# A change to a kernel

A Trainium2 kernel in raw Bass. Each change is traced through the code before it is run; then its result is given, and at the end why.

## The inputs

From the reference program:

~~~python
D_MODEL = 1024
BATCH = 1
SEQ = 128
DEPTH = 2
DEC_BATCH = 1
DEC_SEQ = 512
PAST_LEN = 128
GRID_W = 64
HEAD_DIM = 64
N_HEADS = 8
N_KV_HEADS = 2
GROUP = N_HEADS // N_KV_HEADS
ATTN_W = N_HEADS * HEAD_DIM
KV_W = N_KV_HEADS * HEAD_DIM
WINDOW = 128
BLOCK = 128
HY_W = 512
FILT_EMB = 33
FILT_BANDS = (FILT_EMB - 1) // 2
FILT_HIDDEN = 64
D_FF = 2816
CONV_W = 3
ROPE_BASE = 10000.0
LN_EPS = 1e-5
DEEPNORM_ALPHA = (2 * DEPTH) ** 0.25
DEEPNORM_BETA = (8 * DEPTH) ** -0.25
IN_COLS = ATTN_W + 2 * KV_W + 3 * HY_W + 2 * D_MODEL
SPLITS = [ATTN_W, ATTN_W + KV_W, ATTN_W + 2 * KV_W, ATTN_W + 2 * KV_W + 3 * HY_W,
          ATTN_W + 2 * KV_W + 3 * HY_W + D_MODEL]
kernel_name = 'hybrid_dit_swa_hyena_deepnorm_step'
~~~

The reference program's inputs, by name, type and shape:

~~~text
x_prompt: float32 [1, 128, 1024]
x_sample: float32 [1, 512, 1024]
cache_k: float32 [1, 2, 128, 2, 64]
cache_v: float32 [1, 2, 128, 2, 64]
c: float32 [1, 1024]
c_ctx: float32 [1024]
w_ada: float32 [2, 1024, 6144]
b_ada: float32 [2, 6144]
w_in: float32 [2, 1024, 4352]
attn_sink: float32 [2, 8]
hy_conv_w: float32 [2, 3, 1536]
hy_conv_b: float32 [2, 1536]
filt_w1: float32 [2, 33, 64]
filt_b1: float32 [2, 64]
filt_freq1: float32 [2, 64]
filt_w2: float32 [2, 64, 64]
filt_b2: float32 [2, 64]
filt_freq2: float32 [2, 64]
filt_w3: float32 [2, 64, 1024]
hy_bias: float32 [2, 512]
w_pa: float32 [2, 512, 1024]
w_pb: float32 [2, 512, 1024]
w_out: float32 [2, 1024, 1024]
ln1_g: float32 [2, 1024]
ln1_b: float32 [2, 1024]
w_up: float32 [2, 1024, 5632]
ffn_conv_w: float32 [2, 3, 2816]
ffn_conv_b: float32 [2, 2816]
w_down: float32 [2, 2816, 1024]
ln2_g: float32 [2, 1024]
ln2_b: float32 [2, 1024]
~~~

## The kernel

This version passes the check below. Parts that the changes do not touch are left out, as marked.

~~~python
import math
from contextlib import ExitStack
import numpy as np
import concourse.bass as bass
from concourse import mybir
F32 = mybir.dt.float32
F32R = mybir.dt.float32r
BF16 = mybir.dt.bfloat16
ACT = mybir.ActivationFunctionType
ALU = mybir.AluOpType
P = 128
D_MODEL, DEPTH = 1024, 2
SEQ, DEC_SEQ, PAST = 128, 512, 128
HD, NH, NKV = 64, 8, 2
HY_W, D_FF = 512, 2816
ALPHA = (2 * DEPTH) ** 0.25
LN_EPS = 1e-5
KD = D_MODEL // P
# ... lines 19 to 25 left out
NHY = HY_W // P
# ... lines 27 to 50 left out
def stream():
    order = [(0, "pre", 0), (0, "pre", 1)] + [(0, "ada", s) for s in (6, 4, 7, 5)]
    for layer in range(DEPTH):
# ... lines 54 to 70 left out
assert not _due and DEPTH == 2
# ... lines 72 to 80 left out
PAIRS = 5
# ... lines 82 to 87 left out
KV_SPACE = 3 * HY_W + 16
# ... lines 89 to 102 left out
)
CREDIT = dict(w_split=2, down_mm=2, m_ready=1)
H_FFN, H_NEXT = 2 * KD, 4 * KD
def proj_i(m, c):
    return m + 1 if m < EARLY else EARLY + 2 * (m - EARLY) + c + 1
def half(h):
    return slice(HALF * h, HALF * (h + 1))
def groups(h):
    return ((0, C0, C0 + SEQ), (1, L0, HALF)) if h == 0 else ((1, HALF, ROW - 1),)
def out_i(m, h):
    return 2 * m + 1 + h if m < 4 else m + 5 + 4 * h
def down_i(hf, m, h):
    return 16 * hf + (2 * m + 1 + h if hf == 0 or m < 6 else m + 7 + 2 * h)
def sq_i(w, m, h):
    if w == 0:
        return m + 1 + (4 * h if m >= 4 else 0)
    return 12 + m + 1 + (2 * h if m >= 6 else 0)
def sum_i(w, m, h):
    if w == 0:
        return m + (3 * h if m >= 4 else 0)
    return 9 + m + (h if m >= 6 else 0)
class Counts:
    def __init__(self, order):
        self.order = order
        self.layer, self.n = 0, {}
    def start(self, layer):
        self.layer = layer
    def raised(self, event):
        self.n[event] = self.n.get(event, 0) + 1
        return 1
    def slot_of(self, g):
        return (self.layer * NG + g) % 2
    def due(self, event, n):
        return self.layer * EVENTS[event] + CREDIT.get(event, 0) + n
    def prev(self, event, n):
        return (self.layer - 1) * EVENTS[event] + CREDIT.get(event, 0) + n
    def now(self, event):
        return CREDIT.get(event, 0) + self.n[event]
    def end(self):
        for e, n in self.n.items():
            assert e == self.order or n == DEPTH * EVENTS[e], (e, n, EVENTS[e])
def _program(nc, A):
    st = ExitStack()
    sem = {n: st.enter_context(nc.semaphore(n)) for n in EVENTS}
# ... lines 147 to 153 stand in the diff
    def sb(name, shape, dt=F32, where=st):
        return where.enter_context(nc.sbuf_tensor(name, shape, dt))
    x = sb("x", [P, KD, ROW])
    raw = [sb(f"w_raw{i}", [P, CHUNK]) for i in range(2)]
    whi = [sb(f"w_hi{i}", [P, CHUNK], F32R) for i in range(2)]
    wlo = [sb(f"w_lo{i}", [P, CHUNK], F32R) for i in range(2)]
    par = sb("par", [P, -(-NPAR // 16) * 16])
    ident = sb("ident", [P, P])
    rot = sb("rot", [P, P])
    ones = sb("ones", [P, P])
    mask = sb("mask", [P, 5 * P], BF16)
    cs = sb("cs", [P, KD, 2])
    mod = sb("mod", [P, 48, 2])
    small = sb("small", [P, 128])
    crow = sb("cond_by_row", [P, 2, D_MODEL])
    with ExitStack() as s:
        mask_in = sb("mask_in", [P, 5 * P], F32, s)
        turns = sb("sine_turns", [P, HY_W], F32, s)
    with ExitStack() as s:
        trig = sb("trig", [P, 2, DEC_SEQ], F32, s)
    with ExitStack() as s:
        prod = sb("prod", [P, 2, HY_W], F32, s)
    with ExitStack() as s:
        hsrc = sb("h_src_rows", [P, 2, ROW], F32, s)
    gates = sb("gates", [P, 2, ROW])
    with ExitStack() as s:
        win = sb("windows", [P, 10, HY_W], F32, s)
        w3 = sb("w3", [P, DEPTH, 2 * HY_W], F32, s)
        ssum = sb("filter_sums", [P, 4, HY_W], F32, s)
        fprod = sb("filter_prod", [P, 2, HY_W], F32, s)
    with ExitStack() as s:
        vhi = sb("v_hi", [P, 10, HY_W], F32R, s)
        vlo = sb("v_lo", [P, 10, HY_W], F32R, s)
    hhi = sb("h_hi", [P, KD, ROW], F32R)
    hlo = sb("h_lo", [P, KD, ROW], F32R)
    with ExitStack() as s:
        with ExitStack() as s2:
            q = sb("q", [P, 4, ROW], F32, s2)
        ath = sb("attn_hi", [P, 4, ROW], F32R, s)
        with ExitStack() as s2:
            k = sb("k", [P, 1, ROW], F32, s2)
            vtok = sb("v_tok", [P, NB, P], F32, s2)
            kcT = sb("kcT", [P, P], F32, s2)
            kout = sb("k_out", [P, P], F32, s2)
        with ExitStack() as s2:
            us = sb("u_spec", [P, 2, HY_W], F32, s2)
            uctx = sb("u_context", [P, HY_W], F32, s2)
        sb("k_v_space", [P, KV_SPACE], F32, s)
        atl = sb("attn_lo", [P, 4, ROW], F32R, s)
        x0c = sb("x0c", [P, NHY, ROW], F32, s)
        xu = sb("xu", [P, NHY, ROW], F32, s)
        with ExitStack() as s2:
            sc = sb("scores", [P, NH, 4 * P], F32, s2)
            pt = sb("p_t", [P, 2, 4 * P], F32, s2)
            osb = sb("o_sb", [P, 4 * P], F32, s2)
            zt = sb("z_rows", [P, 2, ROW], F32, s2)
            ca = sb("z_acc", [P, 2, ROW], F32, s2)
            pt_third = sb("p_t_third", [P, 4 * P], F32, s2)
        with ExitStack() as s2:
            hyh = sb("hy_hi", [P, NHY, ROW], F32R, s2)
            hyl = sb("hy_lo", [P, NHY, ROW], F32R, s2)
        with ExitStack() as s2:
            sb("first_spectra_space", [P, 2, 2, HY_W], F32, s2)
            v_first = sb("v_first", [P, 3, 2, HY_W], F32R, s2)
        with ExitStack() as s2:
            gsp = sb("g_spec", [P, 3, 2, HY_W], F32, s2)
            yhi = sb("y_hi", [P, 2, 2, HY_W], F32R, s2)
            ylo = sb("y_lo", [P, 2, 2, HY_W], F32R, s2)
# ... lines 222 to 227 stand in the diff
        with ExitStack() as s2:
            mlb = sb("merged_lo_end", [P, 2, ROW], F32R, s2)
        sb("k_v_space2", [P, KV_SPACE], F32, s)
        with ExitStack() as s2:
            m2_mid = sb("mean_squares", [P, ROW], F32, s2)
        sb("attn_lo_space", [P, 4 * ROW], F32, s)
        mhi = sb("merged_hi", [P, KD, ROW], F32R, s)
        sb("hy_space", [P, 8 * ROW], F32, s)
        mla = sb("merged_lo", [P, KD - 2, ROW], F32R, s)
    with ExitStack() as s:
        sums = sb("sums", [P, 2, ROW], F32, s)
        sq = sb("squares", [P, 2, ROW], F32, s)
        acth = sb("act_hi", [P, FH, ROW], F32R, s)
        actl = sb("act_lo", [P, FH, ROW], F32R, s)
        gz = sb("gate_rows", [P, 2, ROW], F32, s)
        ga = sb("gate_acc", [P, 2, ROW], F32, s)
        m2_last = sb("mean_squares_end", [P, ROW], F32, s)
    with ExitStack() as s:
        ada_home = [None] * ADA_EARLY
        for c in range(2):
            sb(f"ada_space{c}", [P, 2, HY_W], F32, s)
            ada_home[2 + c] = sb(f"ada_early{2 + c}", [P, CHUNK], F32, s)
            ada_home[c] = sb(f"ada_early{c}", [P, CHUNK], F32, s)
    with ExitStack() as s:
        vhi0 = sb("filter_hi", [P, 10, HY_W], F32R, s)
        vlo0 = sb("filter_lo", [P, 10, HY_W], F32R, s)
        gst = sb("g_rows_out", [P, PAIRS, 2, HY_W], F32, s)
        rows0 = sb("mod_rows_first", [P, 2 * D_MODEL], F32, s)
        h1T = sb("h1T", [P, NT], F32, s)
# ... lines 257 to 263 stand in the diff
        w2 = sb("w2", [P, P], F32, s)
        mlpv = sb("mlp_vec", [P, 4], F32, s)
        freq = sb("sine_turns_freq", [P, 2], F32, s)
    g_kept = nc.dram_tensor("g_kept", (DEPTH, P, PAIRS, 2, HY_W), F32, kind="Internal").ap()
    def mlo(d):
        return mla[:, d, :] if d < KD - 2 else mlb[:, d - KD + 2, :]
    gp = st.enter_context(nc.psum_tensor("gemm_psum", [P, 4, 512], F32))
    ax = st.enter_context(nc.psum_tensor("aux_psum", [P, 4, 512], F32))
    def pair(i):
        return gp[:, 2 * (i % 2):2 * (i % 2) + 2, 0:HALF]
    p_t = lambda n: pt_third if n % 3 == 2 else pt[:, n % 3, :]
    pt_bank = lambda n: ax[:, (0, 1, 3)[n % 3], :]
    ut_bank = lambda b: gp[:, b, :] if b < 2 else ax[:, (3, 0, 1)[b - 2], :]
    ot_bank = lambda b: gp[:, 2, :] if b + 1 < NB else ax[:, 2, :]
    spec_bank = lambda r: ax[:, r, :] if r < 2 else gp[:, r % 4, :]
    ROPE_ORDER = [4, 0, 1, 2, 3]
    mlp_bank = lambda lay, n: ax[:, 3 * lay + n, :] if 3 * lay + n < 4 else gp[:, 3 * lay + n - 2, :]
    def two(row):
        return row.rearrange("p (a b) -> p a b", a=2)
    def tok(b):
        at = C0 if b == 0 else L0 + P * (b - 1)
        return slice(at, at + P)
    def u_cols(b):
        at = L0 + 2 * P * ((b - 1) // 2) + (b - 1) % 2
        return CTX if b == 0 else slice(at, at + 2 * P - 1, 2)
    f32 = lambda ap: ap.bitcast(F32)
    AG1, AG2 = small[:, 64:64 + 2 * KD], small[:, 64 + 2 * KD:64 + 4 * KD]
    scf = sc[:, :, :].rearrange("p a b -> p (a b)")
    vrow = scf[:, 0:ROW]
    parc = lambda name, i: par[:, PAR[name] + i:PAR[name] + i + 1]
    cache_k = par[:, PAR["cache_k"]:PAR["cache_k"] + P]
    cache_v = par[:, PAR["cache_v"]:PAR["cache_v"] + P]
    TILES, last_read, n_of = [], [], {}
    for g, (kind, i) in enumerate(GEMM):
        for c in range(1 if kind == "proj" and i < EARLY else
                       {"F": 0, "I": 0, "pa": 0, "k": 1, "v": 1, "down": 1}.get(kind, 2)):
            TILES.append((g, c))
            n = n_of[kind] = n_of.get(kind, 0) + 1
            last_read.append({
                "q": ("qkv_out", n + 4), "k": ("qkv_out", 9), "v": ("qkv_out", 10), "z": ("z_acc", n),
                "gate": ("gate_out", n), "proj": ("proj_out", n), "out": ("out_out", out_i(n - 1, 1)),
                "up": (("up_acc", (n + 1) // 2 + 2), ("up_out", n // 2))[c],
                "down": ("down_out", down_i((n - 1) // KD, (n - 1) % KD, 1))}[kind])
    n_of, chunk_done = {}, []
# ... lines 308 to 341 left out
    GSP_PAIRS = [0, 3, 4, 1, 2]
# ... lines 343 to 352 left out
    def _(sp):
# ... lines 354 to 360 left out
        for n, (L, what, i) in enumerate(STREAM):
# ... lines 362 to 365 left out
            if n >= 2:
# ... lines 367 to 371 left out
                elif before[1] == "ada":
                    sp.wait_ge(sem["ada_t"], 4 * (ADA_LATER.index((before[0], before[2])) + 1))
# ... lines 374 to 392 left out
    def _(pe):
# ... lines 394 to 417 left out
        def filter_rows(l, n0, n1):
            for n in range(n0, n1):
# ... lines 420 to 423 left out
                mm(ax[:, i % 4, :], h2T[:, at:at + P], w3[:, l, HY_W * (n % 2):HY_W * (n % 2 + 1)],
                   start=True, stop=True).then_inc(sem["filt_mm"], 1)
        def g_spectrum(l, pair_):
            places, s = G_V[pair_], PRE_SLOT[0 if pair_ < 3 else 1]
            at = GSP_PAIRS.index(pair_)
            pe.wait_ge(sem["gs_ready"], 10 * l + (2, 6, 6, 10, 10)[at])
            for o in range(2):
                r = 10 * l + 2 * at + o
                if r >= LATE_ROWS + 2:
                    pe.wait_ge(sem["gsp_late"], r - 1 - LATE_ROWS)
                elif r >= 2:
                    pe.wait_ge(sem["gsp_out"], r - 1)
# ... lines 436 to 441 left out
                last.then_inc(sem["gsp_mm"], 1)
# ... lines 443 to 475 left out
        for pair_ in GSP_PAIRS[1:]:
# ... lines 477 to 480 left out
        def tile(g, c, blocks, off, moving, event, ready=None):
            t = TILES.index((g, c))
# ... lines 483 to 496 left out
        def tile_half(g, c, blocks, off, moving, event, hf, ready=None):
            t, s = TILES.index((g, c)), slot_of(g)
# ... lines 499 to 506 left out
        def tile_both(g, c, blocks, off, moving, event, ready=None):
            t = TILES.index((g, c))
# ... lines 509 to 545 left out
        def both(g, moving, event, ready, each=False):
            t0, s = TILES.index((g, 0)), slot_of(g)
# ... lines 548 to 562 left out
        def z_half(g, hf):
            t, s = TILES.index((g, 0)), slot_of(g)
# ... lines 565 to 573 left out
        def h_gemm(g, tiles, event, fresh=False):
            first = HALVED.index(g) + 1 if g in HALVED else 0
# ... lines 576 to 675 left out
        for L in range(DEPTH):
            lane.start(L)
            def q_free(hf, p_):
                if L == 0 and hf == 0:
                    pe.wait_ge(sem["gsp_late"], 5 + p_)
# ... lines 681 to 747 left out
            pe.wait_ge(sem["ut_out"], due("ut_out", 5))
# ... lines 749 to 778 left out
            for pair_ in range(1, PAIRS):
                inverse(pair_, slot_of(gI), pair_ == 1, pair_ == PAIRS - 1)
# ... lines 781 to 843 left out
    def _(act):
# ... lines 845 to 865 left out
        def filter_hi(l, n0, n1):
            for n in range(n0, n1):
                src = ssum[:, 0, :] if n == 0 else dreg[:, (n - 1) % 2, :] if n < 6 else fprod[:, n % 2, :]
                act.wait_ge(sem["gs_src"], 10 * l + n + 1)
                if l:
                    act.wait_ge(sem["gsp_mm"], GS_FREE[n])
                elif n >= 2:
                    act.wait_ge(sem["ada_mm"], 2 if n < 6 else 4)
                run(vhi0[:, GS_V[n], :], src, ACT.Copy).then_inc(sem["gs_hi"], 1)
        def g_rows(l, r0, r1):
            for r in range(r0, r1):
                pair_ = GSP_PAIRS[r // 2]
                act.wait_ge(sem["gsp_mm"], 10 * l + r + 1)
                if l and r == 0:
                    act.wait_ge(sem["g_spill"], 16 * PAIRS)
                run(gst[:, pair_, r % 2, :], gp[:, 2 + r % 2, :], ACT.Copy).then_inc(sem["gsp_out"], 1)
# ... lines 882 to 911 left out
        def split(g):
# ... lines 913 to 921 left out
            else:
                act.wait_ge(sem["gsp_mm"], (16, 20)[g])
            run(whi[s][:, 0:n], raw[st_ % 2][:, 0:n], ACT.Copy).then_inc(sem["w_hi"], raised("w_hi"))
        def split_halves(g):
# ... lines 926 to 933 left out
            else:
                act.wait_ge(sem["gsp_mm"], (16, 20)[g])
# ... lines 936 to 997 left out
        for L in range(DEPTH):
# ... lines 999 to 1028 left out
            if L == 0:
                act.wait_ge(sem["g_spill"], 16 * PAIRS * DEPTH)
# ... lines 1031 to 1074 left out
                run(ureg[:, b - 1, :] if b else uctx[:, :], ut_bank(b), ACT.Copy).then_inc(sem["ut_out"], raised("ut_out"))
# ... lines 1076 to 1097 left out
            for p_ in range(PAIRS):
# ... lines 1099 to 1130 left out
            for m in range(KD):
# ... lines 1132 to 1134 left out
                for c in range(2):
                    act.wait_ge(sem["gate_mm"], due("gate_mm", 2 * m + c + 1))
                    act.wait_ge(sem["m_ready"], due("m_ready", m)) if m else act.wait_ge(sem["hg_ready"], due("hg_ready", KD))
                    t = TILES.index((g, c))
# ... lines 1139 to 1155 left out
            for d in range(KD):
                act.wait_ge(sem["ln_norm"], due("ln_norm", d + 1))
                h_make(H_FFN, 0, d, SH2, SC2)
                if d in (1, 2, 4, 5):
                    square(0, (4, 5, 6, 7)[(1, 2, 4, 5).index(d)], 1)
# ... lines 1161 to 1176 left out
            for hf in range(2):
                for j in range(0 if hf else 2, FH):
# ... lines 1179 to 1184 left out
                    up_gate(jj, pair(TILES.index((g, 0))), two(gz[:, jj % 2, :]), two(ga[:, jj % 2, :]))
# ... lines 1186 to 1194 left out
            if L + 1 < DEPTH:
# ... lines 1196 to 1198 left out
            if L + 1 < DEPTH:
# ... lines 1200 to 1237 left out
    def _(dve):
# ... lines 1239 to 1245 left out
        def sine_arg(lay, n):
# ... lines 1247 to 1249 left out
            TS(arg, mlp_bank(lay, n)[:, 0:b - a], mlpv[:, 2 * lay:2 * lay + 1], freq[:, lay:lay + 1],
               ALU.add, ALU.mult).then_inc(sem["mlp_order"], 1)
            n_ord[0] += 1
            dve.wait_ge(sem["mlp_order"], n_ord[0])
            TS(turn, arg, MAGIC, -MAGIC, ALU.add, ALU.add).then_inc(sem["mlp_order"], 1)
            n_ord[0] += 1
            dve.wait_ge(sem["mlp_order"], n_ord[0])
            TT(arg, arg, turn, ALU.subtract).then_inc(sem["mlp_arg"], 1)
        def pre_split(i):
            n, w, s = STEP[(0, "pre", i)], (F0_BLOCKS, F1_BLOCKS)[i] * P, PRE_SLOT[i]
            dve.wait_ge(sem["pre_hi"], n + 1)
            TT(wlo[s][:, 0:w], raw[n % 2][:, 0:w], f32(whi[s][:, 0:w]), ALU.subtract).then_inc(sem["pre_split"], 1)
        def filter_lo(l, n, src):
            v = GS_V[n]
            dve.wait_ge(sem["gs_hi"], 10 * l + n + 1)
            TT(vlo0[:, v, :], src, f32(vhi0[:, v, :]), ALU.subtract).then_inc(sem["gs_ready"], 1)
        b_ada = lambda v, j0=0, j1=KD: par[:, PAR["b_ada"] + KD * v + j0:PAR["b_ada"] + KD * v + j1]
        def modulation(v, sums_, bias):
            STT(mod[:, KD * v:KD * (v + 1), :], sums_.rearrange("p (j g) -> p j g", g=2),
                float(v in (1, 4)), bias.unsqueeze(2).to_broadcast([P, KD, 2]), ALU.add, ALU.add).then_inc(sem["mod_done"], raised("mod_done"))
        def ada_t(to, c):
            n = STEP[(to, "ada", c)]
            k_ = 4 * ADA_LATER.index((to, c))
            dve.wait_ge(sem[f"raw{n % 2}"], 16 * (n // 2 + 1))
            for t in (2 * c, 2 * c + 1):
                for gr in range(2):
                    first = to == 0 and c < ADA_FIRST
                    if k_ >= 2 - first:
                        dve.wait_ge(sem["ada_t"], k_ - 1 + first)
                    k_ += 1
                    late = to and t >= G2
                    dst = small[:, 2 * (t - G2) + gr:2 * (t - G2) + gr + 1] if late else mod[:, t, gr:gr + 1]
                    V.tensor_tensor_reduce(out=ada_out[:, :] if first else
                                           ax[:, 2 * gr:2 * gr + 2, :].rearrange("p a b -> p (a b)"),
                                           in0=raw[n % 2][:, D_MODEL * (t % 2):D_MODEL * (t % 2 + 1)],
                                           in1=crow[:, gr, :], scale=1.0, scalar=0.0, op0=ALU.mult,
                                           op1=ALU.add, accum_out=dst).then_inc(sem["ada_t"], 1)
                if t % KD == KD - 1 and to == 0 and c >= ADA_FIRST:
                    dve.wait_ge(sem["ada_t"], k_)
                    modulation(t // KD, mod[:, t + 1 - KD:t + 1, :].rearrange("p j g -> p (j g)"), b_ada(t // KD))
        def first_modulation():
            dve.wait_ge(sem["params_in"], 16)
            dve.wait_ge(sem["col_mm"], 2 * ADA_ROWS)
            modulation(0, gp[:, 0, 0:2 * KD], b_ada(0))
            split_at = 2 * ADA_ROWS - KD
            pairs = lambda j0, j1: b_ada(1, j0, j1).unsqueeze(2).to_broadcast([P, j1 - j0, 2])
            STT(mod[:, KD:KD + split_at, :], gp[:, 0, 2 * KD:4 * ADA_ROWS].rearrange("p (j g) -> p j g", g=2), 1.0,
                pairs(0, split_at), ALU.add, ALU.add).then_inc(sem["mlp_order"], 1)
            n_ord[0] += 1
            dve.wait_ge(sem["ada_t"], 4 * (ADA_FIRST - ADA_ROWS))
            late = mod[:, KD + split_at:2 * KD, :]
            dve.wait_ge(sem["mlp_order"], n_ord[0])
            STT(late, late, 1.0, pairs(split_at, KD), ALU.add, ALU.add).then_inc(sem["mod_done"], raised("mod_done"))
        def filter_blocks(l):
            for m in range(5):
                if m:
                    dve.wait_ge(sem["gs_src"], 10 * l + m + 1)
                elif l:
                    dve.wait_ge(sem["gs_ready"], 10)
                for n in (2 * m, 2 * m + 1):
                    i = 10 * l + n
                    dve.wait_ge(sem["filt_mm"], i + 1)
                    TT(fprod[:, n % 2, :], ax[:, i % 4, :], win[:, n, :], ALU.mult).then_inc(sem["filt_out"], 1)
                if m == 1:
                    filter_lo(l, 0, ssum[:, 0, :])
                if m:
                    filter_lo(l, m, dreg[:, (m - 1) % 2, :])
                if m == 1:
                    dve.wait_ge(sem["gs_ready"], 10 * l + 1)
                if m >= 2:
                    dve.wait_ge(sem["gs_ready"], 10 * l + m)
                dve.wait_ge(sem["filt_out"], 10 * l + 2 * m + 2)
# ... lines 1322 to 1328 stand in the diff
                    pre_split(m // 2)
            dve.wait_ge(sem["filt_order"], 4 * (l + 1))
            dve.wait_ge(sem["gs_src"], 10 * l + 6)
            for n in range(4):
                a, b, op = ((0, 2, ALU.add), (1, 3, ALU.add), (0, 2, ALU.subtract), (1, 3, ALU.subtract))[n]
                if n >= 2:
                    dve.wait_ge(sem["gs_ready"], 10 * l + 5 + n)
                TT(fprod[:, n % 2, :], ssum[:, a, :], ssum[:, b, :], op).then_inc(sem["gs_src"], 1)
                filter_lo(l, 5 + n, fprod[:, (n - 1) % 2, :] if n else dreg[:, 0, :])
                if l and n == 0:
                    ada_t(0, 7)
                if l and n == 1:
                    first_modulation()
            filter_lo(l, 9, fprod[:, 1, :])
        dve.wait_ge(sem["mlp_in"], 16 * 4)
        for lay in range(2):
            TS(freq[:, lay:lay + 1], mlpv[:, 2 * lay + 1:2 * lay + 2], 1 / (2 * math.pi), None, ALU.mult)\
                .then_inc(sem["mlp_order"], 1)
            n_ord[0] += 1
        dve.wait_ge(sem["mlp_order"], n_ord[0])
        for lay in range(2):
            for n in range(3):
                sine_arg(lay, n)
        dve.wait_ge(sem["win_first_in"], 16)
        dve.wait_ge(sem["win_rest_in"], 16)
        filter_blocks(0)
        filter_blocks(1)
        V.memset(AG1[:, 0:KD], ALPHA).then_inc(sem["mlp_order"], 1)
        V.memset(AG1[:, KD:2 * KD], 0.0).then_inc(sem["mlp_order"], 1)
        n_ord[0] += 2
        def g_rows_late(r0, r1):
            for r in range(r0, r1):
                dve.wait_ge(sem["gsp_mm"], 10 + r + 1)
                V.tensor_copy(gst[:, GSP_PAIRS[r // 2], r % 2, :], gp[:, 2 + r % 2, :]).then_inc(sem["gsp_late"], 1)
        def split(g):
            s, n = slot_of(g), width(g)
            dve.wait_ge(sem["w_hi"], due("w_hi", g + 1))
            TT(wlo[s][:, 0:n], raw[STEP[(lane.layer, "g", g)] % 2][:, 0:n], f32(whi[s][:, 0:n]), ALU.subtract).then_inc(sem["w_split"], raised("w_split"))
        def split_halves(g, halves=(0, 1)):
            s, w, r = slot_of(g), width(g) // 2, raw[STEP[(lane.layer, "g", g)] % 2]
            for c in halves:
                was, event, n = (("w_hi_first", "w_split_first", HALVED.index(g) + 1), ("w_hi", "w_split", g + 1))[c]
                dve.wait_ge(sem[was], due(was, n))
                cols_ = slice(w * c, w * (c + 1))
                TT(wlo[s][:, cols_], r[:, cols_], f32(whi[s][:, cols_]), ALU.subtract).then_inc(sem[event], raised(event))
        def lo(dst, src, hi_, event_hi, n, event):
            dve.wait_ge(sem[event_hi], due(event_hi, n))
            TT(dst, src, f32(hi_), ALU.subtract).then_inc(sem[event], raised(event))
        def h_lo_row(d):
            lo(hlo[:, d, :], hsrc[:, d % 2, :], hhi[:, d, :], "h_hi", 2 * KD + d + 1, "hg_ready")
        def over_norm(v, g, b, event, by):
# ... lines 1380 to 1384 left out
            TT(sh, sh, tmp, ALU.add).then_inc(sem["dve_order"], raised("dve_order"))
            TT(sc_, sc_, wide(g), ALU.mult).then_inc(sem[event], by)
        def taps(rows, accs, ws, event):
            for tap, a in ((0, 0), (2, 2)):
                for i, (z, acc, w) in enumerate(zip(rows, accs, ws)):
                    if tap and i == 0:
                        dve.wait_ge(sem["dve_order"], now("dve_order"))
                    STT(acc[:, 1:ROW - 1], z[:, a:a + ROW - 2], w(tap), acc[:, 1:ROW - 1],
                           ALU.mult, ALU.add).then_inc(sem[event if tap else "dve_order"], raised(event if tap else "dve_order"))
# ... lines 1394 to 1404 left out
        def rope(r):
            at = ROPE_ORDER.index(r)
# ... lines 1407 to 1413 left out
            TT(row, row, tmp, ALU.add).then_inc(sem["rot_out"], raised("rot_out"))
        def scores(b, n0, n1):
            nk = len(key_blocks[b]) * P
            for n in range(n0, n1):
                dve.wait_ge(sem["qk_mm"], due("qk_mm", NH * b + n + 1))
                V.tensor_tensor_reduce(out=sc[:, n, 0:nk], in0=ax[:, n % 4, 0:nk],
                                          in1=mask[:, P * MASK_AT[b]:P * MASK_AT[b] + nk], scale=1.0,
                                          scalar=-3e38, op0=ALU.add, op1=ALU.max,
                                          accum_out=small[:, n:n + 1]).then_inc(sem["qk_out"], raised("qk_out"))
        def soft(b):
# ... lines 1424 to 1433 left out
            TT(small[:, 24:32], sink, small[:, 8:16], ALU.subtract).then_inc(sem["soft_m"], raised("soft_m"))
            if b:
                attn_lo(b - 1)
        def tpv(b):
            nk = len(key_blocks[b]) * P
            dve.wait_ge(sem["exp_out"], due("exp_out", NH * (b + 1)))
            TT(small[:, 48:56], small[:, 40:48], small[:, 32:40], ALU.add).then_inc(sem["dve_order"], raised("dve_order"))
# ... lines 1441 to 1457 left out
        def attn_lo(b):
            dve.wait_ge(sem["at_hi"], due("at_hi", b + 1))
            TT(atl[:, :, tok(b)], ot_bank(b).rearrange("p (j t) -> p j t", j=4),
                  f32(ath[:, :, tok(b)]), ALU.subtract).then_inc(sem["at_lo"], raised("at_lo"))
        def x0_tap(c, tap):
# ... lines 1463 to 1468 left out
            STT(acc, zt[:, c, tap:tap + ROW - 2], parc("hy_w", 3 * (2 + c) + tap), acc,
                ALU.mult, ALU.add).then_inc(sem[event], raised(event))
        def residual(m, t, gate, event, h):
            parts = groups(h)
            for n, (gr, a, b) in enumerate(parts):
                last = n == len(parts) - 1
                STT(x[:, m, a:b], gp[:, 2 * (t % 2) + h, a - HALF * h:b - HALF * h], mod[:, gate + m, gr:gr + 1],
                    x[:, m, a:b], ALU.mult, ALU.add)\
# ... lines 1477 to 1485 left out
        def sum2(w, m, h=None):
# ... lines 1487 to 1490 left out
            if m == 1:
                STT(sums[:, 1, cols_], sums[:, 1, cols_], LN_EPS * D_MODEL / P, sq[:, 1, cols_], ALU.add, ALU.add)\
                    .then_inc(sem["sum2_out"], raised("sum2_out"))
            else:
                TT(sums[:, 1, cols_], sums[:, 1, cols_], sq[:, m % 2, cols_], ALU.add).then_inc(sem["sum2_out"], raised("sum2_out"))
        def ln_rstd(w, h, before_root=None):
# ... lines 1497 to 1499 left out
            STT(r, r, 1 / D_MODEL, (m2_mid, m2_last)[w][:, half(h)], ALU.mult, ALU.subtract)\
# ... lines 1501 to 1509 left out
        def centre(w, h, d):
            STT(x[:, d, half(h)], ax[:, h, 0:HALF], -1 / D_MODEL, x[:, d, half(h)], ALU.mult, ALU.add)\
# ... lines 1512 to 1523 left out
        def up_mul(jj):
# ... lines 1525 to 1528 left out
                TT(ga[:, sl, half(0)], ga[:, sl, half(0)], gp[:, 2 + jj, 0:HALF], ALU.mult).then_inc(sem["dve_order"], raised("dve_order"))
                TT(ga[:, sl, half(1)], ga[:, sl, half(1)], ax[:, 2 * jj, 0:HALF], ALU.mult).then_inc(sem["up_out"], raised("up_out"))
            else:
                TT(two(ga[:, sl, :]), two(ga[:, sl, :]), pair(TILES.index((at_g("up", jj), 1))), ALU.mult)\
                    .then_inc(sem["up_out"], raised("up_out"))
            lo(actl[:, jj % FH, :], ga[:, sl, :], acth[:, jj % FH, :], "act_hi", jj + 1, "act_ready")
        for L in range(DEPTH):
            lane.start(L)
            dve.wait_ge(sem["params_in"], due("params_in", 16))
            if L == 0:
                g_rows_late(4, 8)
                dve.wait_ge(sem["mask_done"], 1)
                split_halves(0, (0,))
                g_rows_late(8, 9)
                split_halves(0, (1,))
                g_rows_late(9, 10)
                split_halves(1)
            else:
                for v in range(2, 6):
                    modulation(v, mod[:, KD * v:KD * (v + 1), :].rearrange("p j g -> p (j g)") if v < 5 else
                               small[:, 0:2 * KD], b_ada(v))
                dve.wait_ge(sem["mod_done"], now("mod_done"))
            for g in range(1, 4):
                split(g + 1)
            dve.wait_ge(sem["trig_in"], due("trig_in", 16))
            if L == 0:
                dve.wait_ge(sem["g_spill"], 16 * PAIRS * DEPTH)
            for r in ROPE_ORDER[:4]:
                rope(r)
            for i in range(6):
                if i:
                    conv(i - 1)
                split(5 + i)
                if i == 0:
                    rope(ROPE_ORDER[4])
                if i:
                    tpv(i - 1)
                if i < NB:
                    soft(i)
            dve.wait_ge(sem["pads_at"], due("pads_at", 1))
            def u_lo(a, b):
                for n in range(a, b):
                    src = uctx[:, :] if n == 0 else ufold[:, n - 1, :]
                    lo(v_part(US_V[n], True), src, v_part(US_V[n], False), "us_hi", n + 1, "us_ready")
            u_lo(0, 1)
            attn_lo(NB - 1)
            dve.wait_ge(sem["ut_out"], due("ut_out", 5))
            for n in range(4):
                a, b, op = ((0, 2, ALU.add), (1, 3, ALU.add), (0, 2, ALU.subtract), (1, 3, ALU.subtract))[n]
                TT(ufold[:, n, :], ureg[:, a, :], ureg[:, b, :], op).then_inc(sem["us_src"], raised("us_src"))
            dve.wait_ge(sem["us_src"], now("us_src"))
            u_lo(1, 3)
            x0_tap(1, 0)
            u_lo(3, 5)
            x0_tap(1, 2)
            split(gA)
            for p_ in range(3):
                gr, gi = gsp[:, G_SLOT[p_], 0, :], gsp[:, G_SLOT[p_], 1, :]
                ur, ui = spec_bank(2 * p_), spec_bank(2 * p_ + 1)
                dve.wait_ge(sem[("g_first_in", "g_first_in", "g_mid_in", "g_odd_in", "g_last_in")[p_]], 16 * (L + 1))
                dve.wait_ge(sem["usp_mm"], due("usp_mm", 2 * p_ + 1))
                TT(prod[:, 0, :], ur, gr, ALU.mult).then_inc(sem["dve_order"], raised("dve_order"))
                if p_:
                    dve.wait_ge(sem["y_ready"], due("y_ready", 2 * p_))
                TT(us[:, 0, :], ur, gi, ALU.mult).then_inc(sem["usp_out"], raised("usp_out"))
                dve.wait_ge(sem["usp_mm"], due("usp_mm", 2 * p_ + 2))
                TT(us[:, 1, :], ui, gr, ALU.mult).then_inc(sem["dve_order"], raised("dve_order"))
                TT(prod[:, 1, :], ui, gi, ALU.mult).then_inc(sem["usp_out"], raised("usp_out"))
                dve.wait_ge(sem["dve_order"], now("dve_order"))
                dve.wait_ge(sem["usp_out"], now("usp_out"))
                real = p_ < 2
                TT(us[:, 0, :], us[:, 0, :], us[:, 1, :], ALU.add).then_inc(sem["dve_order" if real else "y_src"], raised("dve_order" if real else "y_src"))
                if real:
                    dve.wait_ge(sem["dve_order"], now("dve_order"))
                    V.tensor_copy(us[0:1, 0, :], prod[0:1, 1, :]).then_inc(sem["y_src"], raised("y_src"))
                dve.wait_ge(sem["y_src"], now("y_src"))
                TT(us[:, 1, :], prod[:, 0, :], prod[:, 1, :], ALU.subtract).then_inc(sem["dve_order" if real else "y_src"], raised("dve_order" if real else "y_src"))
                if real:
                    dve.wait_ge(sem["dve_order"], now("dve_order"))
                    V.tensor_copy(us[0:1, 1, :], prod[0:1, 0, :]).then_inc(sem["y_src"], raised("y_src"))
                for o in range(2):
                    ys = Y_SLOT[p_]
                    lo(ylo[:, ys, 1 - o, :], us[:, o, :], yhi[:, ys, 1 - o, :], "y_hi", 2 * p_ + o + 1, "y_ready")
                if p_ == 0:
                    split(gF1)
            split(gI)
            dve.wait_ge(sem["cinv_mm"], due("cinv_mm", 1))
            for j in range(NHY):
                STT(xu[:, j, CTX], xu[:, j, CTX], parc("hy_bias", j), ax[:, 2, P * j:P * (j + 1)],
                       ALU.mult, ALU.add).then_inc(sem["cinv_out" if j == 3 else "dve_order"], raised("cinv_out" if j == 3 else "dve_order"))
            for o in range(2):
                dve.wait_ge(sem["odd_out"], due("odd_out", o + 1))
                dve.wait_ge(sem["usp_mm"], due("usp_mm", 9 + o))
                first = ureg[:, 2 * o, :]
                TT(ureg[:, 2 * o + 1, :], first, spec_bank(8 + o), ALU.subtract).then_inc(sem["usp_out"], raised("usp_out"))
                dve.wait_ge(sem["usp_out"], now("usp_out"))
                TT(first, first, spec_bank(8 + o), ALU.add).then_inc(sem["usp_out"], raised("usp_out"))
            dve.wait_ge(sem["usp_out"], now("usp_out"))
            dve.wait_ge(sem["y_ready"], due("y_ready", 6))
            for at in range(2):
                gr, gi = gsp[:, at, 0, :], gsp[:, at, 1, :]
                ur, ui = ureg[:, at, :], ureg[:, 2 + at, :]
                dve.wait_ge(sem[("g_odd_in", "g_last_in")[at]], 16 * (L + 1))
# ... lines 1632 to 1636 left out
                TT(ur, prod[:, 0, :], prod[:, 1, :], ALU.subtract).then_inc(sem["dve_order"], raised("dve_order"))
                TT(ui, us[:, 0, :], us[:, 1, :], ALU.add).then_inc(sem["dve_order"], raised("dve_order"))
            dve.wait_ge(sem["dve_order"], now("dve_order"))
            for at, op in ((0, ALU.add), (1, ALU.subtract)):
# ... lines 1641 to 1652 left out
            for j in range(NHY):
                rows = xu[:, j, LAT].rearrange("p (a t b) -> p a b t", a=2, b=2)
                same, turned = (ax[:, j, 256 * a:256 * (a + 1)].rearrange("p (b t) -> p b t", b=2) for a in range(2))
                for a in range(2):
                    STT(rows[:, a], rows[:, a], parc("hy_bias", j), same, ALU.mult, ALU.add)\
                        .then_inc(sem["dve_order"], raised("dve_order"))
                dve.wait_ge(sem["dve_order"], now("dve_order"))
                for a, op in ((0, ALU.add), (1, ALU.subtract)):
# ... lines 1661 to 1671 left out
            for m in range(KD):
# ... lines 1673 to 1679 left out
                for c in range(2):
# ... lines 1681 to 1686 left out
                    TT(two(gates[:, c, :]), two(gates[:, c, :]), pair(TILES.index((g + 1, c if m >= EARLY else 0))), ALU.mult)\
# ... lines 1688 to 1690 left out
                TT(gates[:, 0, :], gates[:, 0, :], gates[:, 1, :], ALU.add).then_inc(sem["m_src"], raised("m_src"))
# ... lines 1692 to 1735 left out
            for hf in range(2):
# ... lines 1737 to 1748 left out
                for m in range(KD - 2 * hf):
# ... lines 1750 to 1759 left out
                    if hf and m == 1 and L + 1 < DEPTH:
# ... lines 1761 to 1775 left out
            following = L + 1 < DEPTH
            for d in range(KD):
                ln_mul(1, 0, d)
                if d == 0:
                    down_row(1, 6, 1)
                if d < 2 and following:
                    lane.start(L + 1)
                    split_halves(0, (d,))
                    lane.start(L)
                if d == 3:
                    sum2(1, 6, 1)
                if d == 4:
                    down_row(1, 7, 1)
            if following:
                lane.start(L + 1)
                split_halves(1)
                lane.start(L)
            ln_rstd(1, 1)
            for d in range(KD):
                ln_mul(1, 1, d)
        lane.end()
    @block.gpsimd
    def _(pool):
        lane = Counts("pool_order")
        due, raised, now, slot_of = lane.due, lane.raised, lane.now, lane.slot_of
        G = nc.gpsimd
        for a, e in ((0, 1), (C0 + SEQ, L0), (ROW - 1, ROW)):
            G.memset(x[:, :, a:e], 0.0).then_inc(sem["x_zero"], 1)
        def zero_pads(bufs, event):
            n = 3 * len(bufs)
            for b in bufs:
                for a, e in ((0, 1), (C0 + SEQ, L0), (ROW - 1, ROW)):
                    n -= 1
                    G.memset(b[:, :, a:e], 0.0).then_inc(sem[event if n == 0 else "pool_order"], raised(event if n == 0 else "pool_order"))
        def scaled(by, gate_rows):
            for d in range(KD):
                if gate_rows:
                    pool.wait_ge(sem["hg_ready"], due("hg_ready", d + 1))
                G.tensor_scalar(x[:, d, :], x[:, d, :], by[:, d:d + 1], by[:, KD + d:KD + d + 1], ALU.mult, ALU.add)\
                    .then_inc(sem["x_scaled"], raised("x_scaled"))
        def h_lo(base, h, d):
            n = base + KD * h + d + 1
            pool.wait_ge(sem["h_hi"], due("h_hi", n + KD if base else n))
            G.tensor_tensor(hlo[:, d, half(h)], hsrc[:, d % 2, half(h)], f32(hhi[:, d, half(h)]), ALU.subtract)\
                .then_inc(sem["h_ready"], raised("h_ready"))
        def g_spill(l, n):
            if 10 * l + 2 * n >= LATE_ROWS:
# ... lines 1823 to 1841 stand in the diff
            pool.wait_ge(sem[ev], due(ev, n + (h is None)))
            if m > 1:
                pool.wait_ge(sem["sum1_out"], now("sum1_out"))
            G.tensor_tensor(sums[:, 0, cols_], x[:, 0, cols_] if m == 1 else sums[:, 0, cols_], x[:, m, cols_], ALU.add)\
                .then_inc(sem["sum1_out"], raised("sum1_out"))
        for L in range(DEPTH):
            lane.start(L)
            if L == 0:
                pool.dma_start(par[:, 0:NPAR], A["par"][L]).then_inc(sem["params_in"], 16)
                pool.wait_ge(sem["consts_in"], 16 * 3)
                G.tensor_copy(mask[:, :], mask_in[:, :]).then_inc(sem["mask_done"], 1)
                pool.dma_start(crow[:, :, :], A["cond_rows"]).then_inc(sem["cond_rows_in"], 16)
                pool.wait_ge(sem["mask_done"], 1)
# ... lines 1855 to 1862 stand in the diff
                    for d in range(KD):
# ... lines 1864 to 1874 stand in the diff
            zero_pads([f32(ath[:, :, :]), f32(atl[:, :, :])], "pads_at")
            pool.wait_ge(sem["vt_out"], due("vt_out", 4))
# ... lines 1877 to 1882 stand in the diff
            pool.wait_ge(sem["usp_mm"], due("usp_mm", 4))
            pool.dma_start(gsp[:, 2], g_kept[L, :, 2]).then_inc(sem["g_mid_in"], 16)
            for n in range(5, 9):
                pool.wait_ge(sem["us_hi"], due("us_hi", n + 1))
                G.tensor_tensor(vlo[:, US_V[n], :], ureg[:, n - 5, :], f32(vhi[:, US_V[n], :]), ALU.subtract)\
                    .then_inc(sem["us_rest"], raised("us_rest"))
            for n, name in ((3, "g_odd_in"), (4, "g_last_in")):
                pool.wait_ge(sem["y_src"], due("y_src", 2 * (n - 2)))
                pool.dma_start(gsp[:, G_SLOT[n]], g_kept[L, :, n]).then_inc(sem[name], 16)
            pool.wait_ge(sem["y_ready"], due("y_ready", 10))
            pool.wait_ge(sem["pads_at"], now("pads_at"))
            zero_pads([hsrc], "pads_h")
            if L:
                pool.wait_ge(sem["aff_next"], L)
            scaled(AG1, True)
            pool.wait_ge(sem["m_ready"], due("m_ready", KD))
            pool.wait_ge(sem["x_scaled"], now("x_scaled"))
            zero_pads([hsrc], "pads_h")
            for m in range(1, 4):
                sum1(0, m)
            for m in range(4, KD - 1):
                sum1(0, m, 0)
            for d in range(KD):
                h_lo(H_FFN, 0, d)
                if d == 0:
                    sum1(0, 4, 1)
                if d == 2:
                    sum1(0, 5, 1)
                if d == 4:
                    sum1(0, 6, 1)
            for d in range(KD):
                h_lo(H_FFN, 1, d)
            pool.wait_ge(sem["aff_ffn"], L + 1)
            scaled(AG2, False)
            if L + 1 < DEPTH:
                pool.wait_ge(sem["h_ready"], due("h_ready", 4 * KD))
                zero_pads([hsrc], "pads_h")
                pool.dma_start(small[:, 32:32 + 2 * KD], A["par"][L + 1][:, PAR["b_ada"]:PAR["b_ada"] + 2 * KD])\
                    .then_inc(sem["b_next_in"], 16)
            for m in range(1, KD - 2):
                sum1(1, m)
            sum1(1, 6, 0)
            if L + 1 < DEPTH:
                pool.wait_ge(sem["aff_next"], L + 1)
# ... lines 1927 to 1938 left out
def _dft_constants():
# ... lines 1940 to 1961 left out
    for add in (0, 2):
        re, im = forward(4 * k4 + add, DEC_SEQ // 2, N)
        br, bi = back(4 * k4 + add, DEC_SEQ // 2, N)
        if add == 0:
# ... lines 1966 to 1974 left out
    for rows in two:
        f1 += [m[rows + add] for m in (re, im) for add in (0, DEC_SEQ // 2)]
# ... lines 1977 to 1982 left out
def _shape_constants():
# ... lines 1984 to 2001 left out
    def times(L):
# ... lines 2003 to 2007 left out
        rates = np.abs(np.linspace(math.log(1e-2) / 1.5, math.log(1e-2) / 0.3, HY_W, dtype=np.float32))
# ... lines 2009 to 2023 left out
def _layouts(i):
    out = {}
    D = DEPTH
# ... lines 2027 to 2036 left out
    z = rest[..., 2 * P:2 * P + 3 * HY_W].reshape(D, D_MODEL, 12, P)
    order = [t for n in range(4) for t in (4 + n, 8 + n)] + [0, 1, 2, 3]
    out["w_z"] = chunks(z[:, :, order].reshape(D, D_MODEL, 12 * P), 2)
    ga = rest[..., 2 * P + 3 * HY_W:].reshape(D, D_MODEL, 2, KD, P)
# ... lines 2041 to 2069 left out
    w3 = np.zeros((D, P, 2 * HY_W), np.float32)
# ... lines 2071 to 2080 left out
def kernel(**inputs):
# ... lines 2082 to 2087 left out
    outs = {"y_columns": (KD, P, ROW),
            "out_k": (DEPTH, SEQ, NKV * HD), "out_v": (DEPTH, SEQ, NKV * HD)}
# ... lines 2090 to 2093 left out
    cache = (1, DEPTH, SEQ, NKV, HD)
    y = r["res_y_columns"].reshape(D_MODEL, ROW).T
    return (np.ascontiguousarray(y[None, CTX]), np.ascontiguousarray(y[None, LAT]), r["res_out_k"].reshape(cache), r["res_out_v"].reshape(cache))
~~~

## The check

Each version is built for the chip and then run in the instruction-level simulator with its race detector on. The run must end, and the outputs must be finite and agree with the reference within bounds. A version can fail by a data race, a semaphore race, a deadlock, NaN or inf, wrong values, a read of memory that it has not written, or a refusal by the build. The simulator fills memory that was never written with NaN and refuses most reads of bytes that still belong to an earlier tile.

## Change 1, to the kernel above

~~~diff
--- before.py
+++ after.py
@@ -147,7 +147,7 @@
     for n in ("raw0", "raw1", "ada_mm", "row_first", "col_mm", "ada_t",
               "cond_rows_in", "cond_rows", "gsp_late", "b_next_in", "cond_in", "x_in", "mlp_in", "consts_in", "x_zero",
               "w3_in", "w3_next_in", "ada_in0", "ada_in1", "ada_in2", "ada_in3", "win_first_in", "win_rest_in", "pre_hi", "pre_split", "filt_mm", "filt_out", "filt_order",
-              "gs_src", "g_halves", "gs_hi", "gs_ready", "gsp_mm", "gsp_out", "g_spill", "g_first_in", "g_mid_in", "g_odd_in", "g_last_in",
+              "gs_src", "g_parts_in", "g_halves", "g_kept_odd", "gs_hi", "gs_ready", "gsp_mm", "gsp_out", "g_spill", "g_first_in", "g_mid_in", "g_odd_in", "g_last_in",
               "cond_ready", "mod_next", "aff_ffn", "aff_next", "x_norm", "ident_in", "mlp_mm", "mlp_arg", "mlp_sin", "mlp_order", "mask_done",
               "y_dma"):
         sem[n] = st.enter_context(nc.semaphore(n))
@@ -222,6 +222,8 @@
             ureg = sb("u_blocks", [P, 4, HY_W], F32, s2)
             with ExitStack() as s3:
                 ufold = sb("u_fold", [P, 4, HY_W], F32, s3)
+            with ExitStack() as s3:
+                g_parts = sb("g_odd_parts", [P, 5, HY_W], F32, s3)
             early = sb("attn_projected", [P, EARLY, ROW], F32, s2)
     with ExitStack() as s:
         sb("attn_space", [P, 4 * ROW], F32, s)
@@ -257,7 +259,6 @@
         h2T = sb("h2T", [P, NT], F32, s)
         with ExitStack() as s2:
             feat = sb("feat", [FEAT, NT], F32, s2)
-        g_first = sb("g_first_half", [P, 2, HY_W], F32, s)
         dreg = sb("d_block", [P, 2, HY_W], F32, s)
         ada_out = sb("ada_products", [P, D_MODEL], F32, s)
         w1 = sb("w1", [FEAT, P], F32, s)
@@ -1322,7 +1323,7 @@
                 TT(ssum[:, max(m - 1, 0), :], fprod[:, 0, :], fprod[:, 1, :], ALU.add)\
                     .then_inc(sem["gs_src" if m == 0 else "filt_order"], 1)
                 TT(dreg[:, m % 2, :], fprod[:, 0, :], fprod[:, 1, :], ALU.subtract).then_inc(sem["gs_src"], 1)
-                if l and m == 1:
+                if l and m == 3:
                     dve.wait_ge(sem["cond_rows"], 1)
                     ada_t(0, 6)
                 if l == 0 and m in (0, 2):
@@ -1823,19 +1824,19 @@
                 pool.wait_ge(sem["gsp_late"], 10 * l + 2 * n + 2 - LATE_ROWS)
             else:
                 pool.wait_ge(sem["gsp_out"], 10 * l + 2 * n + 2)
-            pool.dma_start(g_kept[l, :, GSP_PAIRS[n]], g_first[:, :] if n == 1 else gst[:, GSP_PAIRS[n]]).then_inc(sem["g_spill"], 16)
+            pool.dma_start(g_kept[l, :, GSP_PAIRS[n]], gst[:, GSP_PAIRS[n]]).then_inc(sem["g_spill"], 16)
         def g_combine(l):
-            if l:
-                pool.wait_ge(sem["g_spill"], 16 * PAIRS)
-            if l:
-                pool.wait_ge(sem["gsp_late"], 2)
-            pool.wait_ge(sem["gsp_out"], 10 * l + (4 if l else 6))
+            pool.dma_start(g_parts[:, 0:4], g_kept[l, :, 3:5].rearrange("p a b c -> p (a b) c")).then_inc(sem["g_parts_in"], 16)
+            pool.wait_ge(sem["g_parts_in"], 16 * (l + 1))
             for o in range(2):
-                G.tensor_tensor(g_first[:, o, :], gst[:, 3, o, :], gst[:, 4, o, :], ALU.add).then_inc(sem["g_halves"], 1)
-            pool.wait_ge(sem["g_halves"], 4 * l + 2)
-            for o in range(2):
-                G.tensor_tensor(gst[:, 4, o, :], gst[:, 3, o, :], gst[:, 4, o, :], ALU.subtract).then_inc(sem["g_halves"], 1)
-            pool.wait_ge(sem["g_halves"], 4 * l + 4)
+                whole = g_parts[:, 4 if o == 0 else 0, :]
+                G.tensor_tensor(whole, g_parts[:, o, :], g_parts[:, 2 + o, :], ALU.add).then_inc(sem["g_halves"], 1)
+                pool.wait_ge(sem["g_halves"], 4 * l + 2 * o + 1)
+                G.tensor_tensor(g_parts[:, 2 + o, :], g_parts[:, o, :], g_parts[:, 2 + o, :], ALU.subtract)\
+                    .then_inc(sem["g_halves"], 1)
+                pool.wait_ge(sem["g_halves"], 4 * l + 2 * o + 2)
+                pool.dma_start(g_kept[l, :, 3, o], whole).then_inc(sem["g_kept_odd"], 16)
+            pool.dma_start(g_kept[l, :, 4], g_parts[:, 2:4]).then_inc(sem["g_kept_odd"], 16)
         def sum1(w, m, h=None):
             cols_ = slice(0, ROW) if h is None else half(h)
             ev, n = ("out_out", out_i(m, h or 0)) if w == 0 else ("down_out", down_i(1, m, h or 0))
@@ -1855,8 +1856,6 @@
                 pool.wait_ge(sem["mlp_arg"], 6)
                 zero_pads([hsrc], "pads_h")
                 for n in range(PAIRS):
-                    if n == 1:
-                        g_combine(0)
                     g_spill(0, n)
                 g_spill(1, 0)
                 for h in range(2):
@@ -1864,11 +1863,8 @@
                         if h == 0 and d == 3:
                             pool.wait_ge(sem["gs_ready"], 20)
                         h_lo(0, h, d)
-                        if d == KD - 1:
-                            if h:
-                                g_combine(1)
-                            for n in (1, 2) if h else (3, 4):
-                                g_spill(1, n)
+                        if h == 0 and d in (3, 5, 6, 7):
+                            g_spill(1, (1, 2, 3, 4)[(3, 5, 6, 7).index(d)])
             pool.wait_ge(sem["h_ready"], due("h_ready", 2 * KD))
             pool.dma_start(trig[:, :, :], A["trig"]).then_inc(sem["trig_in"], 16)
             pool.wait_ge(sem["qkv_out"], due("qkv_out", 8))
@@ -1877,6 +1873,10 @@
             pool.dma_start(A["out_k"][L], kout[:, :]).then_inc(sem["kv_dma"], 16)
             pool.dma_start(A["out_v"][L], vtok[:, 0, :]).then_inc(sem["kv_dma"], 16)
             pool.wait_ge(sem["kv_dma"], 32 * (L + 1))
+            if L == 0:
+                pool.wait_ge(sem["g_spill"], 16 * PAIRS * DEPTH)
+            g_combine(L)
+            pool.wait_ge(sem["g_kept_odd"], 48 * (L + 1))
             pool.wait_ge(sem["pv_mm"], due("pv_mm", 40))
             pool.wait_ge(sem["g_spill"], 16 * PAIRS * DEPTH)
             pool.dma_start(gsp[:, 0:2], g_kept[L, :, 0:2]).then_inc(sem["g_first_in"], 16)
~~~

### Trace

1. The diff, hunk by hunk.
 - Semaphores: `g_parts_in` and `g_kept_odd` are added.
 - SBUF: `g_parts` [P, 5, HY_W] F32 is added in its own `s3` scope, after the `s3` of `ufold` and before `early`.
 - SBUF: `g_first` is removed, so `dreg`, `ada_out`, `w1`, `w2`, `mlpv` and `freq` move 4096 bytes down.
 - DVE `filter_blocks`: `ada_t(0, 6)` moves from m == 1 to m == 3 of l = 1.
 - Pool `g_spill`: always stores `gst`. `g_combine` now reads DRAM into `g_parts`, makes sum and difference, and stores both.
 - Pool layer 0 preamble: `g_combine` calls removed; spills of l = 1 moved to h = 0, d = 3, 5, 6, 7.
 - Pool after `kv_dma`: `g_combine(L)` and a wait on `g_kept_odd` 48 * (L + 1).

2. Spill indices. `GSP_PAIRS = [0, 3, 4, 1, 2]`, so n = 1 and n = 2 store the raw pairs 3 and 4. For l = 0, n = 1 waits `gsp_out` 4 and n = 2 waits 6, each after the two rows of its pair. For l = 1, `g_rows_late(4, 8)` begins at row 4, which agrees with `LATE_ROWS` 14. Then n = 1 waits `gsp_out` 14, n = 2 `gsp_late` 2, n = 3 4, n = 4 6. These match the rows stored. All ten spills are issued once, so `16 * PAIRS * DEPTH` = 160 is reached.

3. Is `gst` overwritten for l = 1 before the l = 0 spills read it? ACT waits `g_spill` 80 at `if l and r == 0`. DVE writes row 4 after `gsp_mm` 15, and PE row r = 14 waits `gsp_out` 13, which ACT raises after that wait. Pool issues `g_spill(1, 0)` only after `gsp_out` 12, so the count of 80 cannot be met by a later spill. Closed.

4. Moved filter tenants. `feat` now shares its start with `dreg` instead of `g_first`. The first `dreg` write is at m = 0 of l = 0, after `dve.wait_ge(sem["filt_mm"], i + 1)`. Those products read `h2T`, the output of the second MLP layer, and DVE itself has read the `mlp_bank` outputs of the first layer in `sine_arg`. The reads of `feat` come before. Closed.

5. Does the later `ada_t(0, 6)` close a cycle? SP reloads that raw slot only after `sem["ada_t"]` 4 * (index + 1), and streams s in order 6, 4, 7, 5. DVE at m = 2 of l = 1 waits `filt_mm` 15 or 16. A cycle closes if PE demands chunk 5 before the filter rows that DVE awaits ahead of `ada_t(0, 6)`; the PE order there (443 to 475) is left out. The same holds for the earlier spills: pool now blocks after d = 3 for `gsp_out` 14, and the place of `g_rows(1, ...)` on ACT is left out. Nothing printed shows a cycle. These stay open as possibilities only.

6. `g_combine(0)` by hand. The DMA fills slots 0 to 3 with pair 3 (o = 0, 1) and pair 4 (o = 0, 1); `p a b c -> p (a b) c` gives four rows of 512. The wait on `g_parts_in` 16 is full.
 - o = 0: slot 4 = slot 0 + slot 2, `g_halves` 1 awaited; slot 2 = slot 0 - slot 2, `g_halves` 2 awaited; store slot 4 to `g_kept[l, :, 3, 0]`.
 - o = 1: slot 0 = slot 1 + slot 3, awaited at 3; slot 3 = slot 1 - slot 3, awaited at 4; store slot 0 to `[3, 1]`.
 - Last: slots 2 and 3 to `g_kept[l, :, 4]`.
 Slot 0 was last read by the subtraction awaited at 2. For l = 1 the waits are 5, 6, 7, 8. Three DMAs give 48 per layer, awaited. The DRAM reads end before the DRAM writes start, and the loads into `gsp` follow on the same queue after the 48. The operands are SBUF F32, which GPSIMD may use. The values agree with the old sum and difference.

7. Space and neighbours of `g_parts`. Its scope opens right after `ufold` is released, so it starts at the byte where `ufold` starts: slots 0 to 3 are exactly the 8192 bytes of `ufold`, slot 4 the next 2048. `early` starts there as well. Whether the total grows depends on `EARLY`, whose value is left out, as are `CHUNK` and `NPAR`; no total can be formed. Raw `sbuf_tensor` scopes place memory only and add no ordering, so each tenant must be ordered by other means, here by semaphores.

8. Scores and `p_t` space. Within the scope after `xu`, `gsp` 12288, `yhi` 8192, `ylo` 8192 and `ureg` 8192 bytes come first, so `g_parts` starts at 36864. `scores` 16384, `p_t` 4096, `o_sb` 2048, `z_rows` and `z_acc` (four rows of about 644 floats, near 10304) and `p_t_third` 2048 end near 34880. The attention tenants therefore lie below `g_parts`; writing it before `pv_mm` 40 does not touch them.

9. `ufold`. Question: what orders pool's use of `g_parts` before DVE's writes of `ufold` in the same layer? DVE writes `TT(ufold[:, n, :], ureg[:, a, :], ureg[:, b, :], op)` after `dve.wait_ge(sem["pads_at"], due("pads_at", 1))`, `attn_lo(NB - 1)` and `dve.wait_ge(sem["ut_out"], due("ut_out", 5))`. `pads_at` is raised by `zero_pads([f32(ath...), f32(atl...)], "pads_at")`, which stands on pool before the `vt_out` wait, the `out_k` and `out_v` DMAs, the `kv_dma` wait and `g_combine(L)`. It orders nothing after itself.

10. `ut_out` is raised by ACT copying `ut_bank(b)`, PE's transposes. To carry order, ACT or PE would need to wait on something pool raises at or after `g_combine`. The new semaphores `g_parts_in` and `g_kept_odd` and the reused `g_halves` have no wait added outside pool in the diff. The next pool event is `g_first_in`, and the DVE wait on it stands in the spectrum loop, after `ufold` is written. `g_mid_in` and `us_rest` come later still, as does the pool wait `pv_mm` 40. On printed lines no chain runs from pool's accesses to DVE's writes.

11. What is unordered: the load DMA into slots 0 to 3, the four GPSIMD operations, and the stores reading slots 0, 2 and 3, against four DVE writes into slots 0 to 3. The Trainium skill's overview page says the engines run in parallel and meet only through semaphores, and that unsynchronised access to one memory is a hazard. In time pool probably ends before attention does, yet nothing enforces it, and the race detector looks for order.

12. The other direction closes: at L = 1, pool reaches `g_combine(1)` after `qkv_out` of layer 1, which follows all layer 0 reads of `ufold` and `early`.

13. Weighing. The arithmetic, spill counts and DRAM order hold. The possible cycles of step 5 rest on left-out lines. The `g_parts` / `ufold` overlap has no ordering wait in print and is met already in layer 0 on every schedule. The forecast is a data race in SBUF between pool (with its DMAs) and DVE; only an unseen ACT or PE wait on a late pool event would overturn it.

Verdict before the run: it fails with a data race (chance of passing: 27 in 100).

### Result

The version failed with a data race.

~~~text
RaceCondition: Single-core race (core 0)
WRITE(u_fold) without proper synchronization with prior op READ(g_odd_parts) that updates g_kept_odd to 32, but this WRITE only waited on g_kept_odd >= 0. The prior op is SDMA packets on SWDGE queue 0 (qPoolDynamic) engines 0,1,2,3,4,5,6,7,8,9,10,11,12,13,14,15 (#17 on engine 0).
Prior Instruction I-19348 :  PL DMACopy wait:S[g_halves]>=4 out=[dt.float32@g_kept_set+3584:[[5120, 128], [1, 512]]] in=[dt.float32@g_odd_parts_set:[[2560, 128], [1, 512]]] queue=qPoolDynamic mode=Copy oob_is_err=True cce_op=AluOpType.bypass single_packet=False ant_dge_precooked=False  update:S[g_kept_odd]+=16
Current Instruction I-16669 : DVE TensorTensor wait:S[ut_out]>=5 out=[dt.float32@u_fold_set:[[2048, 128], [1, 512]]] in=[dt.float32@u_blocks_set:[[2048, 128], [1, 512]], dt.float32@u_blocks_set+1024:[[2048, 128], [1, 512]]] op=AluOpType.add  update:S[us_src]++1
~~~

## Trying a fix

Step 9 found this fault. The message's read is Pool's store of `g_parts` slot 0, which takes `g_kept_odd` to 32. Its write is DVE's first `ufold` sum, with only `ut_out` 5 awaited. DVE needs all three stores of the layer, hence 48 * (L + 1).

~~~diff
--- before.py
+++ after.py
@@ -1575,4 +1575,5 @@
             attn_lo(NB - 1)
             dve.wait_ge(sem["ut_out"], due("ut_out", 5))
+            dve.wait_ge(sem["g_kept_odd"], 48 * (L + 1))
             for n in range(4):
                 a, b, op = ((0, 2, ALU.add), (1, 3, ALU.add), (0, 2, ALU.subtract), (1, 3, ALU.subtract))[n]
~~~

The full 48 of each layer follows the load, the four sums and differences and all three stores, so every `ufold` write comes after them. Pool cannot raise the next layer's counts before the current 48 is complete. No space changes. Pool's printed waits before `g_combine` concern projections, spills and `out_k`, which likely need no later DVE work. The remaining risk is a left-out tenant or a layer 1 fault that this stop hid. Chance of passing: 86 in 100.

The patched version passed the check.

The run confirms the wait: the race is gone and no deadlock or later fault appeared; the patched version was not run on a chip. It cures the fault and keeps the whole change, giving up the overlap of DVE's `ufold` writes with Pool's combine. The forecast's "likely" rested on left-out lines that produce what Pool awaits. The printed lines show no second place to mend.

## Why change 1 failed

Two engines that use the same bytes, at least one of them writing, need semaphore order between them, as the Trainium skill's overview page says; a shared address gives no order. Before the change the combine ran in `g_first` and `gst` ahead of its last spills, and DVE awaits all spills in layer 0, ahead of `ufold`. A chip has no order here either and could store overwritten data; whether timing would hide it is not run.

The trace in hindsight. The forecast was right for the right cause. Steps 7 and 9 decided it. Step 10 rested partly on left-out ACT and PE lines; the message settles that doubt, since DVE had no knowledge of `g_kept_odd` at all. Step 5's doubt about a cycle over `ada_t(0, 6)` and the earlier spills is settled by the patched version, which keeps both and passed. The unformed space total of step 7 is settled by the build, which gave a program. One clause of step 10 is false: the pool wait `pv_mm` 40 does not come later than `g_first_in`; it stands between the `g_kept_odd` wait and the load that raises `g_first_in`. The slip does not touch the forecast, since that wait still follows `g_combine(L)` and gives DVE no order.

To carry over. When a new buffer is given the address of an existing one in raw Bass, look for a wait on the later tenant's engine, direct or through a chain of other engines' waits, for an event raised after the earlier tenant's accesses have completed, stores to DRAM included; an event the same queue raised before an access does not order that access.
